# A change to a kernel

A Trainium2 kernel in Tile. Each change is traced through the code before it is run; then its result is given, and at the end why.

## The inputs

From the reference program:

~~~python
D_MODEL = 1024
BATCH = 1
SEQ = 1024
DEPTH = 1
CHUNK = 64
P_DIM = 256
SB_HEAD_DIM = 64
SB_WIDTH = 3 * D_MODEL // 8
SB_HEADS = SB_WIDTH // SB_HEAD_DIM
SB_QBLOCK = 128
ML_HEADS = 4
ML_WIDTH = 3 * D_MODEL // 8
ML_HEAD_DIM = ML_WIDTH // ML_HEADS
CONV_K = 4
SGU_WIDTH = D_MODEL - SB_WIDTH - ML_WIDTH
SGU_GROUPS = 4
SGU_GROUP_DIM = SGU_WIDTH // SGU_GROUPS
SGU_BLOCK = 128
IN_SPLITS = (SB_WIDTH, SB_WIDTH, SB_WIDTH, ML_WIDTH, ML_WIDTH, ML_WIDTH, ML_WIDTH, ML_HEADS, ML_HEADS, SGU_WIDTH, SGU_WIDTH)
N_IN = 3 * SB_WIDTH + 4 * ML_WIDTH + 2 * ML_HEADS + 2 * SGU_WIDTH
N_GROUPS = 4
EXPERTS_PER_GROUP = 8
N_EXPERTS = N_GROUPS * EXPERTS_PER_GROUP
TOP_K = 2
D_EXPERT = D_MODEL // 4
MOE_BLOCK = 512
EPS = 1e-6
kernel_name = "hymba_style_sb_mlstm_gmlp_hmoe_ple"
F32 = jnp.float32
~~~

The reference program's inputs, by name, type and shape:

~~~text
x: float32 [1, 1024, 1024]
p: float32 [1, 1, 1024, 256]
norm1_g: float32 [1, 1024]
w_in: float32 [1, 1024, 3208]
conv_w: float32 [1, 4, 768]
conv_b: float32 [1, 768]
igate_b: float32 [1, 4]
fgate_b: float32 [1, 4]
mnorm_g: float32 [1, 384]
sb_out_g: float32 [1, 384]
sgu_ln_g: float32 [1, 256]
sgu_ln_b: float32 [1, 256]
sgu_w: float32 [1, 4, 128, 128]
sgu_b: float32 [1, 4, 128]
sgu_out_g: float32 [1, 256]
w_out: float32 [1, 1024, 1024]
norm2_g: float32 [1, 1024]
router_gw: float32 [1, 1024, 4]
router_gb: float32 [1, 4]
router_ew: float32 [1, 1024, 32]
router_eb: float32 [1, 32]
w_gate: float32 [1, 32, 1024, 256]
w_up: float32 [1, 32, 1024, 256]
w_down: float32 [1, 32, 256, 1024]
ple_norm_g: float32 [1, 1024]
ple_gate_w: float32 [1, 1024, 1024]
ple_proj_w: float32 [1, 256, 1024]
final_g: float32 [1024]
~~~

## The kernel

This version passes the check below. Parts that the changes do not touch are left out, as marked.

~~~python
import math
from contextlib import ExitStack
import concourse.bass as bass
import concourse.tile as tile
from concourse import mybir
from concourse.bass import ds
from concourse.masks import make_identity
from concourse._compat import with_exitstack
F32 = mybir.dt.float32
F16 = mybir.dt.float16
I32 = mybir.dt.int32
AF = mybir.ActivationFunctionType
OP = mybir.AluOpType
AX = mybir.AxisListType
PSUM = bass.MemoryType.PSUM
DRAM = bass.MemoryType.DRAM
P = 128
S = 1024
D = 1024
NT = S // P
KT = D // P
EPS = 1e-6
SW = 64.0
ISW = 1.0 / SW
HA = 6
DA = 64
WA = HA * DA
HM = 4
DM = 96
WM = HM * DM
WU = 256
NG = 4
CQA, CKA, CVA = 0, 384, 768
CQB, CKB, CVB, COB = 1152, 1536, 1920, 2304
CUC = 2696
NE = 32
EPG = 8
DE = 256
CAP = 128
BIG = 1 << 20
ZCLAMP = 40.0
NB = WM + 8
DEBUG=0
NWST = 5
NWS2 = 5
FOUR = {mybir.EngineType.PE, mybir.EngineType.Activation, mybir.EngineType.DVE, mybir.EngineType.Pool}
@with_exitstack
def hybrid_kernel(ctx, tc, x, p, norm1_g, w_in, conv_w, conv_b, igate_b, fgate_b, mnorm_g, sb_out_g,
# ... lines 49 to 53 left out
    def pool(c, name, bufs=1, side="left", space=None):
        kw = {"space": space} if space is not None else {"side": side, "reuse_waits": "tile"}
        return c.enter_context(tc.tile_pool(name=name, bufs=bufs, **kw))
    const = pool(ctx, "const")
    dram = pool(ctx, "dram", space=DRAM)
    ps = pool(ctx, "ps", 1, space=PSUM)
    small = pool(ctx, "small", 4)
    jk = const.tile([P, D], F16, name="jk")
    turn = {}
    def bank(which, name, dt=F32, n=512):
        i = turn.get(which, 0)
        turn[which] = i + 1
        b = which[i % len(which)]
        return ps.tile([P, n], dt, tag="b" + b, name=name)
    def tap(name, view, src):
        if name in dbg:
            nc.sync.dma_start(view(dbg[name]), src)
    def rows(src, n):
        return bass.AP(tensor=src.tensor, offset=src.offset, ap=[[0, P], [1, n]])
    def rsq(ms, n, cnt, name, tag):
        a = small.tile([P, n], F32, name=name + "a", tag=tag + "a")
        nc.vector.tensor_scalar(a, ms, 1.0 / cnt, EPS, op0=OP.mult, op1=OP.add)
        r = small.tile([P, n], F32, name=name + "r", tag=tag + "r")
        nc.gpsimd.tensor_tensor(r, a, nhalf[:, :n], op=OP.pow)
        return r
    def rnorm(src, n, name, tag):
        ms = small.tile([P, 1], F32, name=name, tag=tag + "m")
        nc.scalar.activation(jk[:, :n], src, AF.Square, accum_out=ms)
        return rsq(ms, 1, n, name, tag)
    def split(hi, lo, src, scale):
        nc.scalar.activation(hi, src, AF.Copy, scale=scale)
        nc.vector.scalar_tensor_tensor(lo, src, scale, hi, op0=OP.mult, op1=OP.subtract)
    def mm3(o, a, w, first, last):
        nc.tensor.matmul(o, a[0], w[0], start=first, stop=False)
        nc.tensor.matmul(o, a[0], w[1], start=False, stop=False)
        nc.tensor.matmul(o, a[1], w[0], start=False, stop=last)
    nc.scalar.preload_act_table_set("natural_log_exp_and_others")
    nhalf = const.tile([P, 8], F32, name="nhalf")
    nc.vector.memset(nhalf, -0.5)
    ident = const.tile([P, P], F32, name="ident")
    make_identity(nc, ident)
    identh = const.tile([P, P], F16, name="identh")
    nc.vector.tensor_copy(identh, ident)
    negm = const.tile([P, P], F16, name="negm")
# ... lines 98 to 100 left out
    wmask = const.tile([P, P], F32, name="wmask")
# ... lines 102 to 104 left out
    tri = const.tile([P, P], F16, name="tri")
# ... lines 106 to 108 left out
    ones = const.tile([P, P], F16, name="ones")
    nc.vector.memset(ones, 1.0)
    one1 = const.tile([P, 1], F32, name="one1")
    nc.vector.memset(one1, 1.0)
    gy = const.tile([P, D], F32, name="gy")
    COLS = const.tile([P, 4, NT, HM], F32, name="COLS")
    gates = const.tile([P, 2, NT, HM], F32, name="gates")
    vec = const.tile([P, 64], F32, name="vec")
    zqk = dram.tile([2 * WM, S], F32, name="zqk")
    zvb = dram.tile([S, HM * (DM + 1)], F32, name="zvb")
    zob = dram.tile([S, WM], F32, name="zob")
    zyc = dram.tile([S, WU], F32, name="zyc")
    mxd = dram.tile([NT * HM, P], F32, name="mxd")
    dcd = dram.tile([NT * HM, 1], F32, name="dcd")
    hn2s = dram.tile([S, 2 * D], F16, name="hn2s")
    h2s = dram.tile([S, D], F32, name="h2s")
    pps = dram.tile([S, D], F32, name="pps")
    tab = dram.tile([S * NE, 4], I32, name="tab")
    ys = dram.tile([2 * S, D], F32, name="ys")
    arena = pool(ctx, "arena").tile([P, 36 * S], F16, name="arena")
    def view(off, shape, dt):
        n = math.prod(shape[1:]) * (1 if dt == F16 else 2)
        v = arena[:, off // 2:off // 2 + n]
        if dt != F16:
            v = v.bitcast(dt)
        if len(shape) == 3:
            v = v.rearrange("p (a b) -> p a b", b=shape[2])
        if len(shape) == 4:
            v = v.rearrange("p (a b c) -> p a b c", b=shape[2], c=shape[3])
        return v
    class Slots:
        def __init__(self, **tags):
            self.tags, self.n = tags, dict.fromkeys(tags, 0)
        def tile(self, shape, dt, tag, name=None, bufs=None):
            offs = self.tags[tag]
            self.n[tag] += 1
            return view(offs[(self.n[tag] - 1) % len(offs)], shape, dt)
# ... lines 146 to 150 left out
    def load_w(name, cols):
        n = sum(c[1] for c in cols)
        wh = wp.tile([P, KT, NB], F16, "wh")
        wl = wp.tile([P, KT, NB], F16, "wl")
        parts = []
        def fetch():
            k0 = 2 * len(parts)
            if k0 == KT:
                return
            st = wp.tile([P, 2, NB], F32, "wst")
            o = 0
            for c0, cn in cols:
                nc.sync.dma_start(st[:, :, o:o + cn],
                                  w_in[0, k0 * P:(k0 + 2) * P, c0:c0 + cn].rearrange("(k q) n -> q k n", q=P))
                o += cn
            parts.append((wh[:, k0:k0 + 2, :n], wl[:, k0:k0 + 2, :n], st[:, :, :n]))
        for _ in range(3):
            fetch()
        return wh, wl, parts, fetch
    def split_w(W):
        def lo(h, l, st):
            nc.vector.scalar_tensor_tensor(l, st, SW, h, op0=OP.mult, op1=OP.subtract)
            W[3]()
        for n in range(KT // 2):
            if n:
                lo(*W[2][n - 1])
            h, l, st = W[2][n]
            nc.scalar.activation(h, st, AF.Copy, scale=SW)
            yield
        lo(*W[2][-1])
    def proj(name, m, n, ops, halves=True):
        pz = bank("012", name)
        for k in range(KT):
            a, w = ops(k)
            mm3(pz[:m, :n], a, w, k == 0, k == KT - 1)
            if halves and k == KT // 2 - 1:
                yield None
        yield pz
    def projT(name, W, c0, m, half):
        sl = slice(half * 512, half * 512 + 512)
        return proj(name, m, 512, lambda k: ([w[:, k, c0:c0 + m] for w in W[:2]], (hTh[:, k, sl], hTl[:, k, sl])))
    def projN(name, W, n, t, halves=True):
        sl = slice(t * P, t * P + P)
        return proj(name, P, n, lambda k: ((hTh[:, k, sl], hTl[:, k, sl]), [w[:, k, :n] for w in W[:2]]), halves)
    cR = ExitStack()
    yap = pool(cR, "yap", 1, "right")
    ya = yap.tile([P, NT, WA], F32, name="ya")
    wop = pool(cR, "wop", 1, "right")
    woh = wop.tile([P, KT, D], F16, name="woh")
    wol = wop.tile([P, KT, D], F16, name="wol")
# ... lines 201 to 206 left out
    at = pool(cA, "at", 2, "right")
    vp = pool(cA, "vp", 1, "right")
    V = vp.tile([P, NT, HA, 2, DA], F16, name="V")
    def qk_out(QK, qp, kp, half):
        QH, QL, KS = QK
        A, B = slice(0, 64), slice(64, 128)
# ... lines 213 to 228 left out
    def proj_qk(j, W, QK, *halves):
        for half in halves:
            yield projT(f"pq{j}{half}", W, 0, P, half), lambda pz: qk_out(QK, pz, None, half)
            yield projT(f"pk{j}{half}", W, P, P, half), lambda pz: qk_out(QK, None, pz, half)
    def qk_tiles(j):
        if j % 2:
            return [wol[:, 2 * n:2 * n + 2] for n in range(3)]
        return [qkp.tile([P, 2, S], F16, name=f"{n}{j}", tag=n) for n in ("QH", "QL", "KS")]
    QKS = [qk_tiles(0)]
    with ExitStack() as cx:
        xp = pool(cx, "xp", 3, "right")
        g1 = xp.tile([P, D], F32, name="g1", bufs=1)
        vrow = xp.tile([64, P], F32, name="vrow", bufs=1)
        nc.vector.memset(vrow, 0.0)
        for t in range(NT):
            sl = slice(t * P, t * P + P)
            xt = xp.tile([P, D], F32, name=f"x{t}", tag="x")
            nc.sync.dma_start(xt, x[0, sl, :])
            if t == 0:
                nc.scalar.dma_start(g1, rows(norm1_g, D))
                WV = load_w("wv", [(CVA, WA)])
# ... lines 250 to 263 left out
            src = pz[:, :WA].rearrange("p (h d) -> p h d", d=DA)
            split(V[:, t, :, 0, :], V[:, t, :, 1, :], src, ISW)
            if t % 4 == 3:
                for mms, then in proj_qk(0, W0, QKS[0], t // 4):
# ... lines 268 to 281 left out
        sw = xp.tile([P, NG, P], F32, name="sw", bufs=1)
# ... lines 283 to 296 left out
    def advance(gens=side):
        for g in list(gens):
            if next(g, side) is side:
                gens.remove(g)
    def sgu(i):
        u, vt = uv[:, i, 0], uv[:, i, 1].rearrange("p (g d) -> p g d", g=NG)
        st = u2.tile([P, NG, 6], F32, name=f"st{i}", tag="st")
        mv = u2.tile([P, NG, 2], F32, name=f"mv{i}", tag="mv")
# ... lines 305 to 309 left out
        vn = wp.tile([P, NG, 64], F32, "vn")
# ... lines 311 to 320 left out
        yc = u2.tile([P, WU], F32, name=f"yc{i}", tag="yc")
        for g in range(NG):
            gs = slice(g * 64, g * 64 + 64)
            nc.vector.scalar_tensor_tensor(yc[:, gs], pm[:, gs], vec[:, 46 + g:47 + g], u[:, gs],
                                           op0=OP.add, op1=OP.mult)
# ... lines 326 to 331 left out
    def uv_out(pz, a, t):
        nc.scalar.activation(uv[:, t, a], pz[:, :WU], AF.Copy, scale=ISW)
        yield
        if a and t == NT - 1:
            nc.scalar.activation(uv, uv, AF.Gelu_apprx_tanh)
            nc.scalar.preload_act_table_set("natural_log_exp_and_others")
            side.append(sgu_all())
    def proj_uv(a, W):
        for t in range(NT):
            yield projN(f"puv{a}{t}", W, WU, t, False), lambda pz: uv_out(pz, a, t)
    def sgu_all():
        live = []
        for n in range(2 * NT + 8):
            if n % 2 == 0 and n < 2 * NT:
                live.append(sgu(n // 2))
            for g in list(live):
                if next(g, side) is side:
                    live.remove(g)
            yield
        state["sgu"] = 1
    def ob_out(pz, t):
        zr = wp.tile([P, HM * (DM + 1)], F32, "zr")[:, :WM]
        nc.vector.tensor_scalar(gates[:, :, t], pz[:, WM:WM + 8].rearrange("p (q h) -> p q h", q=2), ISW, None, op0=OP.mult)
        nc.vector.tensor_scalar(zr, pz[:, :WM], -ISW, ZCLAMP, op0=OP.mult, op1=OP.min)
        yield
        nc.scalar.activation(zr, zr, AF.Exp)
        nc.scalar.activation(zr, zr, AF.Ln, bias=one1)
        nc.scalar.activation(zr, zr, AF.Exp, scale=-1.0)
        yield
        nc.gpsimd.tensor_tensor(zr, zr, gy[:, WA:WA + WM], op=OP.mult)
# ... lines 362 to 364 left out
    def proj_ob(W):
        for t in range(NT):
            yield projN(f"pob{t}", W, WM + 8, t), lambda pz: ob_out(pz, t)
    def vb_out(pz, t):
        zr = wp.tile([P, HM, DM + 1], F32, "zr")
        nc.gpsimd.memset(zr[:, :, DM:], 1.0)
        nc.scalar.activation(zr[:, :, :DM], pz[:, :WM].rearrange("p (h d) -> p h d", h=HM), AF.Copy, scale=ISW)
        yield
        nc.sync.dma_start(zvb[t * P:(t + 1) * P, :], zr.rearrange("p h d -> p (h d)"))
    def proj_vb(W):
        for t in range(NT):
            yield projN(f"pvb{t}", W, WM, t), lambda pz: vb_out(pz, t)
    cxs = {}
    def conv_out(pz, jj, half):
        if half == 0:
            cxs[jj] = ev.tile([P, S + 3], F32, name=f"cx{jj}", tag="cx")
            nc.gpsimd.memset(cxs[jj][:, 0:3], 0.0)
        cx_ = cxs[jj]
        nc.scalar.activation(cx_[:, 3 + half * 512:3 + half * 512 + 512], pz, AF.Copy, scale=ISW)
        if half == 0:
            return
        yield
        ca = ev.tile([P, S], F32, name=f"ca{jj}", tag="ca", bufs=3)
# ... lines 388 to 393 left out
        sg = ev.tile([P, S], F32, name=f"cs{jj}", tag="ca", bufs=3)
# ... lines 395 to 397 left out
        nc.scalar.activation(sg, sg, AF.Ln, bias=one1)
        nc.scalar.activation(sg, sg, AF.Exp, scale=-1.0)
        nc.gpsimd.tensor_tensor(ca, ca, sg, op=OP.mult)
        nc.sync.dma_start(zqk[jj * P:(jj + 1) * P, :], ca)
        state["conv"] += 1
    def proj_conv(b, W):
        for j in range(3):
            for half in range(2):
                yield (projT(f"pc{3 * b + j}{half}", W, j * P, P, half),
                       lambda pz: conv_out(pz, 3 * b + j, half))
    def gate_rows():
        R = NT * HM
        gr = su.tile([R, 5, P], F32, name="gr")
        li, lf, ga, m0, nm = (gr[:, n] for n in range(5))
        e1, e2, e3 = lf, ga, m0
        gb = su.tile([R, 4], F32, name="gb")
# ... lines 414 to 416 left out
        mi = su.tile([1, 2 * R + HM], F32, name="mi")
# ... lines 418 to 438 left out
        be = mi[:, HM + R:2 * R + HM]
# ... lines 440 to 455 left out
        nc.sync.dma_start(dcd, e2[:, P - 1:P])
        nc.scalar.activation(e3, m0, AF.Exp, scale=-1.0, bias=gb[:, 2:3])
        yield
        pt = bank("012", "grc")
# ... lines 460 to 464 left out
    def w_out_all():
        def fetch(k):
            st = wp.tile([P, D], F32, "wo")
            nc.sync.dma_start(st, w_out[0, k * P:(k + 1) * P, :])
            return st
        live = [fetch(0), fetch(1)]
        for k in range(KT):
            yield
            split(woh[:, k], wol[:, k], live.pop(0), SW)
            if k + 2 < KT:
                live.append(fetch(k + 2))
    class Step:
        def __init__(self, h, i):
            self.h, self.i, self.n = h, i, (i + 1) * P
        def scores(self):
            QH, QL, KS = QKS[self.h // 2]
            h, i, n, q = self.h, self.i, self.n, self.h % 2
            tsl = slice(i * P, i * P + P)
            self.z = []
            for s0 in range(0, n, 512):
# ... lines 485 to 492 left out
        def clamp(self):
            self.w = 512 if self.n <= 512 else S
            self.zc = at.tile([P, self.w], F32, name=f"zc{self.h}{self.i}", tag=f"zc{self.w}")
            for s0, m, pz in self.z:
                nc.vector.tensor_scalar(self.zc[:, s0:s0 + m], pz[:, :m], 0.125, ZCLAMP, op0=OP.mult, op1=OP.min)
        def softplus(self):
            self.sp = at.tile([P, self.w], F32, name=f"sp{self.h}{self.i}", tag=f"sp{self.w}", bufs=1)
            nc.scalar.activation(self.sp[:, :self.n], self.zc[:, :self.n], AF.Exp)
            nc.scalar.activation(self.sp[:, :self.n], self.sp[:, :self.n], AF.Ln, bias=one1)
        def sums(self):
            n, sp = self.n, self.sp[:, :self.n]
            nc.vector.tensor_tensor_scan(sp[:, ::-1], one1.to_broadcast([P, n]), sp[:, ::-1],
                                         0.0, op0=OP.mult, op1=OP.add)
            nc.gpsimd.tensor_tensor(self.zc[:, :n], self.zc[:, :n], sp, op=OP.subtract)
        def weights(self):
            nc.scalar.activation(self.zc[:, :self.n], self.zc[:, :self.n], AF.Exp)
        def turned(self):
            h, i = self.h, self.i
            self.t = []
            for s0 in range(0, i + 1, 4):
                m = min(4, i + 1 - s0)
                pt = bank("56", f"at{h}{i}{s0}")
                for b in range(m):
                    nc.tensor.transpose(pt[:, b * P:(b + 1) * P], self.zc[:, (s0 + b) * P:(s0 + b + 1) * P], ident)
                self.t.append((m, pt))
        def high(self):
            self.a = []
            for s, (m, pt) in enumerate(self.t):
                ah = at.tile([P, 512], F16, name=f"ah{self.h}{self.i}{s}", tag="ah", bufs=3)
                nc.scalar.activation(ah[:, :m * P], pt[:, :m * P], AF.Copy)
                self.a.append(ah)
        def low(self):
            for s, (m, pt) in enumerate(self.t):
                al = at.tile([P, 512], F16, name=f"al{self.h}{self.i}{s}", tag="al", bufs=3)
                nc.vector.tensor_tensor(al[:, :m * P], pt[:, :m * P], self.a[s][:, :m * P], op=OP.subtract)
                self.a[s] = [(self.a[s][:, b * P:(b + 1) * P], al[:, b * P:(b + 1) * P]) for b in range(m)]
        def values(self):
            self.pa = bank("7", f"av{self.h}{self.i}")[:, :P].rearrange("p (l d) -> p l d", l=2)
            for sb, (ah, al) in enumerate(sum(self.a, [])):
                nc.tensor.matmul(self.pa.rearrange("p l d -> p (l d)"), ah,
                                 V[:, sb, self.h].rearrange("p l d -> p (l d)"), start=(sb == 0), stop=False)
                nc.tensor.matmul(self.pa[:, 0, :], al, V[:, sb, self.h, 0, :], start=False, stop=(sb == self.i))
        def finish(self):
            h, i = self.h, self.i
            nc.vector.tensor_reduce(ya[:, i, h * DA:(h + 1) * DA], self.pa.rearrange("p l d -> p d l"),
                                    axis=AX.X, op=OP.add)
            if h == HA - 1:
                side.append(self.norm())
        def norm(self):
            i = self.i
            r = rnorm(ya[:, i], WA, f"ra{i}", "na")
            yield
            nc.vector.scalar_tensor_tensor(ya[:, i], ya[:, i], r, gy[:, 0:WA], op0=OP.mult, op1=OP.mult)
            tap("y", lambda d: d[i * P:(i + 1) * P, 0:WA], ya[:, i])
    bc = lambda a, n: a.unsqueeze(2).to_broadcast([P, HM, n])
    v97 = lambda a: a[:, :HM * 97].rearrange("p (h d) -> p h d", d=97)
    class Rows:
        def __init__(self, c):
            self.c, self.sl, self.early = c, slice(c * P, c * P + P), c < 2
        def tile(self, shape, tag, bufs=1):
            if self.early:
                return wp.tile(shape, F32, tag)
            return m3.tile(shape, F32, name=f"{tag}{self.c}", tag=tag, bufs=bufs)
        def bank(self, which, name):
            return bank("012" if self.early else which, name)
        def load_m(self):
            c, sl = self.c, self.sl
            self.qk = m2.tile([DM, 2 * HM, P], F32, name=f"qk{c}", tag="qk")
            nc.sync.dma_start(self.qk, zqk.rearrange("(a c) s -> c a s", c=DM)[:, :, sl])
            self.WT = m2.tile([P, HM, P], F32, name=f"WT{c}", tag="WT")
            nc.sync.dma_start(self.WT, bass.AP(tensor=mxd.tensor, offset=mxd.offset + c * HM * P,
                                               ap=[[0, P], [P, HM], [1, P]]))
            self.va = m2.tile([P, HM, DM + 1], F32, name=f"va{c}", tag="va")
            nc.sync.dma_start(self.va.rearrange("p h d -> p (h d)"), zvb[sl, :])
            self.sg = m2.tile([P, WM], F32, name=f"sg{c}", tag="sg")
            nc.sync.dma_start(self.sg, zob[sl, :])
        def load_y(self):
            self.yc = self.tile([P, WU], "ycl", 2)
            nc.sync.dma_start(self.yc, zyc[self.sl, :])
        def load_x(self):
            self.xt = o2.tile([P, D], F32, name=f"xr{self.c}", tag="xr")
            nc.sync.dma_start(self.xt, x[0, self.sl, :])
        def chunk(self):
            self.decay()
            yield
            self.scores()
            yield
            self.reads()
            yield
            self.state()
            self.scale()
            yield
            self.gated()
            T[self.c + 2].load_m()
        def decay(self):
            for h in range(HM):
                nc.vector.scalar_tensor_tensor(self.WT[:, h], self.WT[:, h], COLS[:, 0, self.c, h:h + 1], wmask,
                                               op0=OP.add, op1=OP.min)
            nc.scalar.activation(self.WT, self.WT, AF.Exp)
        def scores(self):
            c, qk = self.c, self.qk
            pS = self.bank("2", f"pS{c}")
            for h in range(HM):
                nc.tensor.matmul(pS[:, h * P:(h + 1) * P], qk[:, HM + h], qk[:, h], start=True, stop=True)
            if c < NT - 1:
                pk = self.bank("3", f"pkt{c}")
                for h in range(HM):
                    nc.tensor.transpose(pk[:, h * DM:(h + 1) * DM], qk[:, HM + h], ident[:DM, :DM])
            self.Pm = self.tile([P, HM, P], "Pm")
            nc.vector.tensor_tensor(self.Pm, pS.rearrange("p (h t) -> p h t", t=P), self.WT, op=OP.mult)
            if c < NT - 1:
                self.kt = self.tile([P, HM * DM], "kt")
                nc.scalar.activation(self.kt, pk[:, :HM * DM], AF.Copy)
                self.vw = self.tile([P, HM, DM + 1], "vw")
                nc.gpsimd.tensor_tensor(self.vw, self.va, bc(COLS[:, 1, c], DM + 1), op=OP.mult)
        def reads(self):
# ... lines 609 to 612 left out
            nd = self.tile([P, HM, DM + 1], "nd")
            if c:
                pi = self.bank("5", f"pi{c}")
                for h in range(HM):
                    nc.tensor.matmul(pi[:, h * 97:(h + 1) * 97], self.qk[:, h], Cst[:, h], start=True, stop=True)
                nc.vector.tensor_tensor(nd, v97(pi), bc(COLS[:, 2, c], DM + 1), op=OP.mult)
                nc.vector.tensor_tensor(nd, nd, v97(pn), op=OP.add)
            else:
                nc.vector.tensor_copy(nd, v97(pn))
            dn = small.tile([P, HM], F32, name=f"dn{c}", tag="dn")
            nc.vector.scalar_tensor_tensor(dn, nd[:, :, DM], -1.0, COLS[:, 3, c], op0=OP.mult, op1=OP.max)
            nc.vector.tensor_tensor(dn, dn, nd[:, :, DM], op=OP.max)
            rd = small.tile([P, HM], F32, name=f"rd{c}", tag="rd")
            nc.vector.reciprocal(rd, dn)
            self.hh = m2.tile([P, HM, DM], F32, name=f"hh{c}", tag="hh")
            nc.vector.tensor_tensor(self.hh, nd[:, :, 0:DM], bc(rd, DM), op=OP.mult)
            tap("hb_raw", lambda d: d[self.sl, :].rearrange("q (h d) -> q h d", d=DM), self.hh)
            self.ms = small.tile([P, HM], F32, name=f"msm{c}", tag="ms4")
            for h in range(HM):
                nc.scalar.activation(jk[:, :DM], self.hh[:, h], AF.Square, accum_out=self.ms[:, h:h + 1])
        def state(self):
            c = self.c
            if c == NT - 1:
                return
            pc = self.bank("3", f"pcs{c}")
            for h in range(HM):
# ... lines 639 to 642 left out
            else:
                for h in range(HM):
                    nc.vector.scalar_tensor_tensor(Cst[:, h], Cst[:, h], DC[:, c, h:h + 1], pc[:DM, h * 97:(h + 1) * 97],
                                                   op0=OP.mult, op1=OP.add)
        def scale(self):
            self.rm = rsq(self.ms, HM, DM, f"rm{self.c}", "nm")
            self.yb = self.hh.rearrange("p h d -> p (h d)")
            nc.vector.tensor_tensor(self.yb, self.yb, self.sg, op=OP.mult)
        def gated(self):
            nc.vector.tensor_tensor(self.hh, self.hh, bc(self.rm, DM), op=OP.mult)
            hf = self.yb
            tap("y", lambda d: d[self.sl, WA:WA + WM], hf)
        def turned(self):
            t = self.c
            self.yT = o2.tile([P, 2, KT, P], F16, name=f"yT{t}", tag="yT")
            pts = []
            for a, y in enumerate((ya[:, t], self.yb)):
                pt = bank("67", f"yt{t}{a}")
                for b in range(3):
                    nc.tensor.transpose(pt[:, b * P:(b + 1) * P], y[:, b * P:(b + 1) * P], ident)
                nc.tensor.transpose(pt[:, 3 * P:], self.yc[:, a * P:(a + 1) * P], ident)
                pts.append(pt.rearrange("p (k t) -> p k t", t=P))
            for a, pt in enumerate(pts):
                split(self.yT[:, 0, 4 * a:4 * a + 4], self.yT[:, 1, 4 * a:4 * a + 4], pt, 1.0)
        def out_mm(self, nh, j0=0, j1=KT):
            ns = slice(nh * 512, nh * 512 + 512)
            if j0 == 0:
                self.po = bank("01", f"po{self.c}{nh}")
            for j, k in list(enumerate(KMAP))[j0:j1]:
                mm3(self.po, (self.yT[:, 0, j], self.yT[:, 1, j]), (woh[:, k, ns], wol[:, k, ns]), j == 0, j == KT - 1)
        def residual(self, nh):
            t = self.c
            if nh == 0:
                self.h2 = o3.tile([P, D], F32, name=f"h2{t}", tag="h2")
            ns = slice(nh * 512, nh * 512 + 512)
            nc.vector.scalar_tensor_tensor(self.h2[:, ns], self.po, ISW, self.xt[:, ns], op0=OP.mult, op1=OP.add)
            if nh:
                if t < NT - 1:
                    nc.sync.dma_start(h2s[self.sl, :], self.h2)
                tap("h2", lambda d: d[self.sl, :], self.h2)
                self.r = rnorm(self.h2, D, f"ro{t}", "no")
        def normed(self):
            t = self.c
            nc.vector.scalar_tensor_tensor(self.xt, self.h2, self.r, g2, op0=OP.mult, op1=OP.mult)
            self.hl = o2.tile([P, 2, D], F16, name=f"hl{t}", tag="hl")
            nc.scalar.activation(self.hl[:, 0], self.xt, AF.Copy)
            eng = nc.vector if t == NT - 1 else nc.gpsimd
            eng.tensor_tensor(self.hl[:, 1], self.xt, self.hl[:, 0], op=OP.subtract)
            eng = nc.gpsimd if t == NT - 1 else nc.sync
            eng.dma_start(hn2s[self.sl, :], self.hl.rearrange("p a n -> p (a n)"))
        def hidden(self):
            t = self.c
            self.hT = o2.tile([P, 2, KT, P], F16, name=f"h2T{t}", tag="h2T", bufs=1)
            for a in range(2):
                pt = bank("67", f"h2t{t}{a}", F16, 1024)
                for k in range(KT):
                    nc.tensor.transpose(pt[:, k * P:(k + 1) * P], self.hl[:, a, k * P:(k + 1) * P], identh)
                (nc.vector.tensor_copy if a and t < NT - 1 else nc.scalar.copy)(self.hT[:, a], pt.rearrange("p (k t) -> p k t", t=P))
        def logits(self):
            t = self.c
            pr = self.pr = bank("2", f"pr{t}")[:, :72].rearrange("p (a n) -> p a n", a=2)
            for k in range(KT):
                nc.tensor.matmul(pr.rearrange("p a n -> p (a n)"), self.hT[:, 0, k], wr[:, k].rearrange("p a n -> p (a n)"),
                                 start=(k == 0), stop=False)
                nc.tensor.matmul(pr[:, 0, :], self.hT[:, 1, k], wr[:, k, 0], start=False, stop=(k == KT - 1))
        def route(self):
            t = self.c
            ls = small.tile([P, 36], F32, name=f"ls{t}", tag="ls")
            nc.vector.tensor_reduce(ls, self.pr.rearrange("p a n -> p n a"), axis=AX.X, op=OP.add)
            lt = small.tile([P, 36], F32, name=f"lt{t}", tag="lt")
            nc.vector.scalar_tensor_tensor(lt, ls, ISW, rb, op0=OP.mult, op1=OP.add)
            tap("lg", lambda d: d[self.sl, :], lt)
            sm = self.sm = lambda n, name, dt=F32: small.tile([P, n], dt, name=f"{name}{t}", tag=name)
            gl, el = lt[:, 0:4], lt[:, 4:36]
            gm = sm(1, "gm")
            nc.vector.tensor_reduce(gm, gl, axis=AX.X, op=OP.max)
            gx = sm(4, "gx")
            nc.vector.tensor_scalar(gx, gl, gm, None, op0=OP.subtract)
            gs = sm(1, "gs")
            nc.scalar.activation(gx, gx, AF.Exp, accum_out=gs)
            eq = sm(4, "eq")
            nc.vector.scalar_tensor_tensor(eq, gl, gm, wi, op0=OP.is_equal, op1=OP.mult)
            top = sm(1, "top")
            nc.vector.tensor_reduce(top, eq, axis=AX.X, op=OP.max)
            nc.vector.tensor_scalar(eq, eq, top, -1e30, op0=OP.is_lt, op1=OP.mult)
            em = sm(NE, "em")
            nc.vector.tensor_tensor(em.rearrange("p (g e) -> p g e", e=EPG), el.rearrange("p (g e) -> p g e", e=EPG),
                                    eq.unsqueeze(2).to_broadcast([P, 4, EPG]), op=OP.add)
            mx = sm(8, "mx")
            nc.vector.max(mx, em)
            ix = sm(8, "ix", mybir.dt.uint32)
            nc.vector.max_index(ix, mx, em)
            dx = sm(1, "dx")
            nc.vector.tensor_tensor(dx, mx[:, 1:2], mx[:, 0:1], op=OP.subtract)
            nc.scalar.activation(dx, dx, AF.Exp)
            xf = sm(2, "xf")
            nc.vector.tensor_copy(xf, ix[:, 0:2])
            self.M = [sm(NE, "M1"), sm(NE, "M2")]
            for k in range(2):
                nc.vector.tensor_scalar(self.M[k], ei, xf[:, k:k + 1], None, op0=OP.is_equal)
            self.Mh = sm(NE, "Mh", F16)
            nc.vector.tensor_tensor(self.Mh, self.M[0], self.M[1], op=OP.add)
            dn = sm(1, "den")
            nc.vector.scalar_tensor_tensor(dn, dx, 1.0, gs, op0=OP.add, op1=OP.mult)
            nc.vector.reciprocal(dn, dn)
            nc.vector.tensor_scalar(vf32[:, t, 0, 2:3], dn, ISW, None, op0=OP.mult)
            nc.vector.scalar_tensor_tensor(vf32[:, t, 1, 2:3], dx, ISW, dn, op0=OP.mult, op1=OP.mult)
        def slots(self, which="2"):
            t, sm, M = self.c, self.sm, self.M
            pp_ = bank(which, f"ppos{t}")[:, :NE]
            nc.tensor.matmul(pp_, tri, self.Mh, start=True, stop=False)
            nc.tensor.matmul(pp_, ones, Macc, start=False, stop=True)
            nc.vector.tensor_tensor(Macc, Macc, self.Mh, op=OP.add)
            slot = sm(NE, "slot")
            nc.vector.scalar_tensor_tensor(slot, pp_, float(NE), ei, op0=OP.mult, op1=OP.add)
            sf = sm(2, "sf")
            for k in range(2):
                nc.vector.scalar_tensor_tensor(M[k], M[k], 1.0, slot, op0=OP.mult, op1=OP.mult, accum_out=sf[:, k:k + 1])
            si = sm(2, "si", I32)
            for k in range(2):
                nc.gpsimd.tensor_copy(si[:, k:k + 1], sf[:, k:k + 1])
                s_ = nc.gpsimd.indirect_dma_start(
                    out=tab, out_offset=bass.IndirectOffsetOnAxis(ap=si[:, k:k + 1], axis=0),
                    in_=vals[:, t, k, :], in_offset=None)
                for o in sc:
                    tc.declare_no_dep(s_.ins, o.ins, reason="distinct rows")
                sc.append(s_)
    def projections():
# ... lines 771 to 778 left out
        W = load_w(*jobs[0][:2])
        for _ in split_w(W):
# ... lines 781 to 796 left out
        for n, job in enumerate(jobs):
# ... lines 798 to 802 left out
            W = nxt
    KMAP = (0, 1, 2, 6, 3, 4, 5, 7)
    T = [Rows(c) for c in range(NT)]
    with tc.manual_schedule(engines=FOUR):
        todo = projections()
        NJ, NS, LAG = 88, HA * NT, 8
        steps = [Step(h, i) for h in range(HA) for i in (0, 7, 1, 6, 2, 5, 3, 4)]
        done = 0
        def stage(s, *fns):
            if 0 <= s < NS:
                for f in fns:
                    getattr(steps[s], f)()
        m2, wo = None, w_out_all()
        for s in range(NS + LAG):
            if state["sgu"] and state["wvb"]:
# ... lines 818 to 820 left out
            if m2 is None and state["conv"] == 6 and state["gates"]:
                cU.close()
                cL.close()
                cM = ExitStack()
                m2 = pool(cM, "m2", 2)
                for t in range(2):
                    T[t].load_m()
                    T[t].load_y()
                DC = m2.tile([DM, NT, HM], F32, name="DC", bufs=1)
                Cst = m2.tile([DM, HM, DM + 1], F32, name="Cst", bufs=1)
                nc.sync.dma_start(DC, bass.AP(tensor=dcd.tensor, offset=dcd.offset, ap=[[0, DM], [1, HM * NT]])
                                  .rearrange("p (s h) -> p s h", h=HM))
                first = s
            if m2 is not None and s - first in (1, 3):
                side.append(T[(s - first) // 2].chunk())
            for g in fresh:
# ... lines 837 to 848 left out
            want = min(NJ, int(NJ * (s + 1) / (NS + LAG - 2)))
            if done < want:
                next(todo)
                done += 1
            stage(s - 6, "values")
            while done < want:
                next(todo)
                done += 1
            stage(s - 4, "turned")
            stage(s, "scores")
            advance(quick)
            if DEBUG:
                print(s, done, state, m2 is not None, wo is None)
        while side:
            advance()
# ... lines 864 to 868 left out
    m3 = pool(cM, "m3", 1)
    cO = ExitStack()
    o2 = pool(cO, "o2", 2, "right")
    lo = pool(cO, "lo", 1, "right")
    o3 = pool(cO, "o3", 2, "right")
    g2 = lo.tile([P, D], F32, name="g2")
    wr = lo.tile([P, KT, 2, 36], F16, name="wr")
    rb = lo.tile([P, 36], F32, name="rb")
    T[0].load_x()
    T[1].load_x()
    nc.gpsimd.dma_start(g2, rows(norm2_g, D))
    wrs = view(65536, [P, KT, 36], F32)
    nc.sync.dma_start(wrs[:, :, 0:4], router_gw[0].rearrange("(k q) n -> q k n", q=P))
    nc.sync.dma_start(wrs[:, :, 4:36], router_ew[0].rearrange("(k q) n -> q k n", q=P))
    split(wr[:, :, 0], wr[:, :, 1], wrs, SW)
    nc.gpsimd.dma_start(rb[:, 0:4], rows(router_gb, 4))
    nc.gpsimd.dma_start(rb[:, 4:36], rows(router_eb, 32))
    fill = view(69632, [P, NE * S // P // 4, 4], I32)
    nc.gpsimd.memset(fill, 0)
    nc.gpsimd.memset(fill[:, :, 0:2], BIG)
    for a in range(4):
        nc.gpsimd.dma_start(tab.rearrange("(a q r) c -> a q r c", q=P, a=4)[a], fill)
    wi = lo.tile([P, 4], F32, name="wi")
    nc.gpsimd.iota(wi, pattern=[[-1, 4]], base=4, channel_multiplier=0, allow_small_or_imprecise_dtypes=True)
    ei = lo.tile([P, NE], F32, name="ei")
    nc.gpsimd.iota(ei, pattern=[[1, NE]], base=0, channel_multiplier=0, allow_small_or_imprecise_dtypes=True)
    vals = lo.tile([P, NT, 2, 4], I32, name="vals")
# ... lines 896 to 900 left out
    Macc = lo.tile([P, NE], F16, name="Macc")
# ... lines 902 to 904 left out
    class Expert:
        def __init__(self, e, w, wst, g, wx=None, tb=None, xg=None):
            self.e, self.w, self.wst, self.g, self.wx, self.tb, self.xg = e, w, wst, g, wx, tb, xg
            self.st = [None] * 3
        def fetch(self, wst, a):
            if a < 2:
                st = wst.tile([P, KT, DE], F32, name=f"gst{self.e}{a}", tag="wst")
            else:
                st = wst.tile([P, 2, D], F32, name=f"dst{self.e}", tag="wst")
            nc.sync.dma_start(st, self.w[a].rearrange("(k q) n -> q k n", q=P))
            self.st[a] = st
        def split_g(self, a):
            if a == 0:
                self.gw = [self.g.tile([P, KT, 2 * DE], F16, name=f"g{p_}{self.e}", tag=f"g{p_}") for p_ in "hl"]
            cs = slice(a * DE, (a + 1) * DE)
            split(self.gw[0][:, :, cs], self.gw[1][:, :, cs], self.st[a], SW)
        def split_d(self):
            self.dw = [self.wx.tile([P, 2, D], F16, name=f"d{p_}{self.e}", tag=f"d{p_}") for p_ in "hl"]
            split(self.dw[0], self.dw[1], self.st[2], SW)
        def gather(self):
            nc.gpsimd.indirect_dma_start(
                out=self.xg.rearrange("p a k n -> p (a k n)"), out_offset=None, in_=hn2s,
                in_offset=bass.IndirectOffsetOnAxis(ap=self.tb[:, 0:1], axis=0),
                bounds_check=S - 1, oob_is_err=False)
        def turned(self):
            self.xT = self.wx.tile([P, 2, KT, P], F16, name=f"xT{self.e}", tag="xT")
            for a in range(2):
                pt = bank("01", f"xt{self.e}{a}", F16, 1024)
                for k in range(KT):
                    nc.tensor.transpose(pt[:, k * P:(k + 1) * P], self.xg[:, a, k], identh)
                (nc.vector.tensor_copy if a else nc.scalar.copy)(self.xT[:, a], pt.rearrange("p (k t) -> p k t", t=P))
        def up(self):
            self.pg = bank("23", f"pg{self.e}")
            for k in range(KT):
                mm3(self.pg, (self.xT[:, 0, k], self.xT[:, 1, k]), (self.gw[0][:, k], self.gw[1][:, k]), k == 0, k == KT - 1)
        def act(self):
            sg_ = self.wx.tile([P, DE], F32, name=f"sgl{self.e}", tag="sgl", bufs=1)
            nc.scalar.activation(sg_, self.pg[:, :DE], AF.Silu, scale=ISW)
            self.hm = self.wx.tile([P, DE], F32, name=f"hm{self.e}", tag="hm")
            nc.vector.scalar_tensor_tensor(self.hm, self.pg[:, DE:], ISW, sg_, op0=OP.mult, op1=OP.mult)
        def hidden(self):
            ph = bank("4", f"ph{self.e}")
            for k in range(2):
                nc.tensor.transpose(ph[:, k * P:(k + 1) * P], self.hm[:, k * P:(k + 1) * P], ident)
            self.hT = self.wx.tile([P, 2, 2, P], F16, name=f"hT{self.e}", tag="hT")
            split(self.hT[:, 0], self.hT[:, 1], ph[:, :2 * P].rearrange("p (k t) -> p k t", t=P), 1.0)
        def down(self):
            self.pd = []
            for nh in range(2):
                ns = slice(nh * 512, nh * 512 + 512)
                pd = bank("56", f"pd{self.e}{nh}")
                for k in range(2):
                    mm3(pd, (self.hT[:, 0, k], self.hT[:, 1, k]), (self.dw[0][:, k, ns], self.dw[1][:, k, ns]),
                        k == 0, k == 1)
                self.pd.append(pd)
        def scaled(self):
            self.yo = self.wx.tile([P, D], F32, name=f"yo{self.e}", tag="yo")
            for nh, pd in enumerate(self.pd):
                nc.scalar.activation(self.yo[:, nh * 512:nh * 512 + 512], pd, AF.Copy, scale=self.tb.bitcast(F32)[:, 2:3])
        def scatter(self):
            s_ = nc.gpsimd.indirect_dma_start(
                out=ys, out_offset=bass.IndirectOffsetOnAxis(ap=self.tb[:, 1:2], axis=0),
                in_=self.yo, in_offset=None, bounds_check=2 * S - 1, oob_is_err=False)
            if self.e != "o":
                for o in ysc:
                    tc.declare_no_dep(s_.ins, o.ins, reason="distinct rows")
                ysc.append(s_)
        def run(self):
            for a in range(3):
                self.fetch(self.wst, a)
                if a < 2:
                    self.split_g(a)
                else:
                    self.split_d()
            self.gather()
            for f in (self.turned, self.up, self.act, self.hidden, self.down, self.scaled, self.scatter):
                f()
    E = [Expert(e, (w_gate[0, e], w_up[0, e], w_down[0, e]), wst, gpool) for e in range(NE)]
    pst = wst.tile([P, 2, D], F32, name="pjs", tag="wst")
# ... lines 984 to 988 left out
    def feed(pools):
        for w in pools:
            if todo:
                e, a = todo.pop(0)
                E[e].fetch(w, a)
    feed([wst] * 3)
    pin = wst.tile([P, NT, 2 * P], F32, name="pin", tag="wst")
    nc.sync.dma_start(pin, p[0, 0].rearrange("(t q) n -> q t n", q=P))
    pw = gpool.tile([P, 2, 2, D], F16, name="pj", tag="gh")
    class Embed:
        def __init__(self, t):
            self.t, self.pd = t, {}
        def turned(self):
            t = self.t
            ptr = bank("4", f"ptr{t}")
            for k in range(2):
                nc.tensor.transpose(ptr[:, k * P:(k + 1) * P], pin[:, t, k * P:(k + 1) * P], ident)
            self.pT = view(65536 + t * 1024, [P, 2, 2, P], F16)
            split(self.pT[:, 0], self.pT[:, 1], ptr[:, :2 * P].rearrange("p (k t) -> p k t", t=P), 1.0)
        def mm(self, nh):
            ns = slice(nh * 512, nh * 512 + 512)
            pd = self.pd[nh] = bank("35", f"ppd{self.t}{nh}")
            for k in range(2):
                mm3(pd, (self.pT[:, 0, k], self.pT[:, 1, k]), (pw[:, 0, k, ns], pw[:, 1, k, ns]), k == 0, k == 1)
        def out(self, nh):
            if nh == 0:
                self.po = m2.tile([P, D], F32, name=f"ppo{self.t}", tag="qk")
            nc.scalar.activation(self.po[:, nh * 512:nh * 512 + 512], self.pd[nh], AF.Copy, scale=ISW)
            if nh:
                nc.scalar.dma_start(pps[self.t * P:(self.t + 1) * P, :], self.po)
    U = [Embed(t) for t in range(NT)]
    done = [0]
    def embed(n):
        for _ in range(n):
            i = done[0]
            done[0] += 1
            if i < 2 * NT:
                U[i // 2].mm(i % 2)
            if i:
                U[(i - 1) // 2].out((i - 1) % 2)
            if i % 2 == 0 and i // 2 + 1 < NT:
                U[i // 2 + 1].turned()
    def at_(c, f, *a):
        if 0 <= c < NT:
            getattr(T[c], f)(*a)
    cnt = const.tile([1, NE], F32, name="cnt")
    mxi = const.tile([1, 1], I32, name="mxi")
    cnti = const.tile([1, NE], I32, name="cnti")
    mxc = const.tile([1, 1], F32, name="mxc")
    zero = const.tile([P, 1], F16, name="zero")
    tabs = const.tile([P, NE, 4], I32, name="tabs")
    def counts():
        pcn = bank("2", "pcn")[:, :NE]
        nc.tensor.matmul(pcn, ones, Macc, start=True, stop=True)
        nc.vector.tensor_copy(cnt, pcn[0:1])
        nc.vector.tensor_scalar(zero, Macc[:, 0:1], 0.0, None, op0=OP.mult)
        nc.vector.tensor_reduce(mxc, cnt, axis=AX.X, op=OP.max)
        nc.vector.tensor_copy(cnti, cnt)
        nc.vector.tensor_copy(mxi, mxc)
        nc.gpsimd.dma_start(tabs, tab[0:P * NE].rearrange("(q e) c -> q e c", e=NE))
    with tc.manual_schedule(engines=FOUR):
        T[0].turned()
        T[2].decay()
        T[2].load_y()
        for s in range(2, NT + 1):
            at_(s - 3, "residual", 1)
            at_(s, "scores")
            at_(s - 1, "turned")
            at_(s + 1, "load_y")
            if s == 3:
                split(pw[:, 0], pw[:, 1], pst, SW)
                feed([wst])
            at_(s - 2, "out_mm", 0)
            at_(s - 3, "normed")
            if s > 2:
                at_(s - 1, "load_x")
            at_(s, "reads")
            at_(s - 4, "hidden")
            at_(s - 2, "residual", 0)
            at_(s - 2, "out_mm", 1)
            at_(s, "state")
            at_(s, "scale")
            at_(s, "gated")
            at_(s - 5, "slots")
            at_(s + 1, "decay")
            at_(s - 4, "logits")
            at_(s - 4, "route")
            at_(s + 2, "load_m")
            if s == 5:
                E[0].split_g(0)
                feed([wst])
            if s == 6:
                E[0].split_g(1)
                feed([wst])
        n = NT - 1
        T[n - 1].residual(1)
        U[0].turned()
        T[n].out_mm(0)
        T[n - 1].normed()
        T[n - 3].slots()
        T[n - 2].hidden()
        T[n].residual(0)
        T[n].out_mm(1, 0, 4)
# ... lines 1092 to 1097 left out
        T[n].normed()
        embed(2)
        T[n - 1].logits()
        T[n].hidden()
        T[n - 1].route()
        nc.gpsimd.dma_start(h2s[T[n].sl, :], T[n].h2)
        T[n].logits()
        embed(1)
        T[n - 1].slots("01")
        T[n].route()
        embed(1)
        T[n].slots("01")
        counts()
        embed(2 * NT - 3)
    cO.close()
    cM.close()
    cR.close()
    hp3 = pool(ctx, "hp3", 3, "right")
    fg = hp3.tile([P, D], F32, name="fg", bufs=1)
    g3 = hp3.tile([P, D], F32, name="g3", bufs=1)
# ... lines 1118 to 1122 left out
    NX = 3
    xgs = [xgp.tile([P, 2, KT, P], F16, name=f"xg{i}") for i in range(NX)]
    for xg in xgs:
        nc.vector.tensor_copy(xg.rearrange("p a k n -> p (a k n)"), zero.to_broadcast([P, 2 * D]))
    def at_e(e, f, *a):
        if 0 <= e < NE:
            getattr(E[e], f)(*a)
    over = nc.values_load(mxi, min_val=0, max_val=S)
    with tc.If(over > CAP):
        with tc.tile_pool(name="ovc", bufs=1, side="right") as ovc:
            with tc.For_i(0, NE) as e:
                with tc.For_i(1, S // CAP) as b:
                    n_e = nc.values_load(cnti[:, ds(e, 1)], min_val=0, max_val=S)
                    with tc.If(n_e > b * CAP):
                        tb = ovc.tile([P, 4], I32, name="tbo")
# ... lines 1138 to 1145 left out
    def load_h3(t):
        h3 = hp3.tile([P, D], F32, name=f"h3{t}", tag="h3")
        (nc.sync if t > 2 else nc.scalar).dma_start(h3, h2s[t * P:(t + 1) * P, :])
        h3s.append(h3)
# ... lines 1150 to 1153 left out
    def gate_w(nh):
        pg_.append([gpool.tile([P, KT, 2 * DE], F16, name=f"pg{a}{nh}", tag=f"g{a}") for a in "hl"])
        for n in range(2):
            cs = slice(n * DE, (n + 1) * DE)
            split(pg_[-1][0][:, :, cs], pg_[-1][1][:, :, cs], pst[2 * nh + n], SW)
    with tc.manual_schedule(engines=FOUR):
        nc.scalar.activation(jk[:, :1], U[-1].pT[:, 0, 1, -1:], AF.Silu)
        E[0].turned()
        E[1].split_g(0)
        E[0].split_d()
        E[1].split_g(1)
        for e in range(NE + 2):
# ... lines 1166 to 1169 left out
            at_e(e, "act")
            at_e(e + 1, "turned")
            at_e(e, "hidden")
            at_e(e + 2, "split_g", 0)
# ... lines 1174 to 1180 left out
            if e == NE - 3:
                for n in range(4):
                    st = ws2.tile([P, KT, DE], F32, name=f"pgs{n}", tag="wst")
# ... lines 1184 to 1191 left out
    class Gate:
        def __init__(self, t):
            self.t, self.sl = t, slice(t * P, t * P + P)
        def load(self):
            t = self.t
            if t >= 3:
                load_h3(t)
            self.h3 = h3s[t]
            self.pq = g5.tile([P, D], F32, name=f"pq{t}", tag="pq", bufs=3)
            nc.sync.dma_start(self.pq, pps[self.sl, :])
            self.y0 = g5.tile([P, 2, D], F32, name=f"y0{t}", tag="y0", bufs=3)
            nc.sync.dma_start(self.y0, ys.rearrange("(k s) n -> s k n", k=2)[self.sl])
        def add(self):
            for a in range(2):
                nc.vector.tensor_tensor(self.h3, self.h3, self.y0[:, a], op=OP.add)
            tap("h3", lambda d: d[self.sl, :], self.h3)
            self.r = rnorm(self.h3, D, f"rg{self.t}", "n3")
        def norm(self):
            self.hn = g5.tile([P, D], F32, name=f"hn{self.t}", tag="hn")
            nc.vector.scalar_tensor_tensor(self.hn, self.h3, self.r, g3, op0=OP.mult, op1=OP.mult)
        def turned(self):
            t = self.t
            self.hT = g5.tile([P, 2, KT, P], F16, name=f"h3T{t}", tag="h3T")
            for k0 in range(0, KT, 4):
                pt = bank("01", f"h3t{t}{k0}")
                for k in range(4):
                    nc.tensor.transpose(pt[:, k * P:(k + 1) * P], self.hn[:, (k0 + k) * P:(k0 + k + 1) * P], ident)
                split(self.hT[:, 0, k0:k0 + 4], self.hT[:, 1, k0:k0 + 4], pt.rearrange("p (k t) -> p k t", t=P), 1.0)
        def mm(self, nh):
            if nh == 0:
                self.gt = g5.tile([P, D], F32, name=f"gt{self.t}", tag="gt")
            self.pg = bank("2356", f"pgt{self.t}{nh}")
            for k in range(KT):
                mm3(self.pg, (self.hT[:, 0, k], self.hT[:, 1, k]), (pg_[nh][0][:, k], pg_[nh][1][:, k]), k == 0, k == KT - 1)
        def gate(self, nh):
            ns = slice(nh * 512, nh * 512 + 512)
            nc.scalar.activation(self.gt[:, ns], self.pg, AF.Tanh, scale=0.5 * ISW)
            nc.vector.scalar_tensor_tensor(self.gt[:, ns], self.gt[:, ns], 1.0, self.pq[:, ns], op0=OP.add, op1=OP.mult)
            nc.vector.scalar_tensor_tensor(self.h3[:, ns], self.gt[:, ns], 0.5, self.h3[:, ns], op0=OP.mult, op1=OP.add)
        def out(self):
            r = rnorm(self.h3, D, f"rf{self.t}", "n4")
            nc.vector.scalar_tensor_tensor(self.gt, self.h3, r, fg, op0=OP.mult, op1=OP.mult)
            nc.sync.dma_start(out[0, self.sl, :], self.gt)
    G = [Gate(t) for t in range(NT)]
    def at_g(t, f, *a):
        if 0 <= t < NT:
            getattr(G[t], f)(*a)
    G[0].load()
    G[1].load()
    with tc.manual_schedule(engines=FOUR):
        at_g(0, "add")
        at_g(0, "norm")
        at_g(0, "turned")
        at_g(1, "add")
        at_g(1, "norm")
        for t in range(NT + 1):
            at_g(t + 2, "load")
            at_g(t - 1, "gate", 1)
            at_g(t, "mm", 0)
            at_g(t - 1, "out")
            at_g(t + 2, "add")
            at_g(t + 1, "turned")
            at_g(t, "gate", 0)
            at_g(t, "mm", 1)
            at_g(t + 2, "norm")
_INS = ['x', 'p', 'norm1_g', 'w_in', 'conv_w', 'conv_b', 'igate_b', 'fgate_b', 'mnorm_g', 'sb_out_g',
# ... lines 1258 to 1260 left out
_OUTS = [((1, 1024, 1024), 'float32')]
def kernel(**inputs):
# ... lines 1263 to 1269 left out
    for name in _INS:
        a = _np.ascontiguousarray(inputs[name])
        arrays[f"in_{name}_dram"] = a
        args.append(nc.dram_tensor(f"in_{name}_dram", a.shape, _mybir.dt.from_np(a.dtype), kind="ExternalInput").ap())
    for i, (shape, dtype) in enumerate(_OUTS):
        dt = _mybir.dt.from_np(_np.dtype(dtype))
        args.append(nc.dram_tensor(f"out_{i}_dram", shape, dt, kind="ExternalOutput").ap())
# ... lines 1277 to 1279 left out
    got = tuple(r.results[0][f"out_{i}_dram"] for i in range(len(_OUTS)))
    return got[0]
~~~

## The check

Each version is built for the chip and then run in the instruction-level simulator with its race detector on. The run must end, and the outputs must be finite and agree with the reference within bounds. A version can fail by a data race, a semaphore race, a deadlock, NaN or inf, wrong values, a read of memory that it has not written, or a refusal by the build. The simulator fills memory that was never written with NaN and refuses most reads of bytes that still belong to an earlier tile. Tile gives a tile its slot at its first write; tiles of one tag take their slots in the order in which the code first writes them, while other ready work may be reordered; a deadlock over slots is found when the kernel is built.

## Change 1, to the kernel above

~~~diff
--- before.py
+++ after.py
@@ -1003,7 +1003,7 @@
             ptr = bank("4", f"ptr{t}")
             for k in range(2):
                 nc.tensor.transpose(ptr[:, k * P:(k + 1) * P], pin[:, t, k * P:(k + 1) * P], ident)
-            self.pT = view(65536 + t * 1024, [P, 2, 2, P], F16)
+            self.pT = view(65536 + t % 4 * 1024, [P, 2, 2, P], F16)
             split(self.pT[:, 0], self.pT[:, 1], ptr[:, :2 * P].rearrange("p (k t) -> p k t", t=P), 1.0)
         def mm(self, nh):
             ns = slice(nh * 512, nh * 512 + 512)
@@ -1011,17 +1011,20 @@
             for k in range(2):
                 mm3(pd, (self.pT[:, 0, k], self.pT[:, 1, k]), (pw[:, 0, k, ns], pw[:, 1, k, ns]), k == 0, k == 1)
         def out(self, nh):
-            if nh == 0:
-                self.po = m2.tile([P, D], F32, name=f"ppo{self.t}", tag="qk")
-            nc.scalar.activation(self.po[:, nh * 512:nh * 512 + 512], self.pd[nh], AF.Copy, scale=ISW)
-            if nh:
-                nc.scalar.dma_start(pps[self.t * P:(self.t + 1) * P, :], self.po)
+            ns = slice(nh * 512, nh * 512 + 512)
+            po = view(69632 + nh * 2048, [P, 512], F32)
+            nc.scalar.activation(po, self.pd[nh], AF.Copy, scale=ISW)
+            nc.scalar.dma_start(pps[self.t * P:(self.t + 1) * P, ns], po)
     U = [Embed(t) for t in range(NT)]
     done = [0]
+    EM = (0, 0, 0, 0, 0, 1, 1, 1, 1, 1)
+    EN = (0, 0, 0, 0, 0, 0, 0, 0, 0, 0)
     def embed(n):
         for _ in range(n):
             i = done[0]
             done[0] += 1
+            if i > 2 * NT:
+                return
             if i < 2 * NT:
                 U[i // 2].mm(i % 2)
             if i:
@@ -1058,7 +1061,10 @@
             if s == 3:
                 split(pw[:, 0], pw[:, 1], pst, SW)
                 feed([wst])
+            if s == 4:
+                U[0].turned()
             at_(s - 2, "out_mm", 0)
+            embed(EM[s])
             at_(s - 3, "normed")
             if s > 2:
                 at_(s - 1, "load_x")
@@ -1066,6 +1072,7 @@
             at_(s - 4, "hidden")
             at_(s - 2, "residual", 0)
             at_(s - 2, "out_mm", 1)
+            embed(EN[s])
             at_(s, "state")
             at_(s, "scale")
             at_(s, "gated")
@@ -1082,7 +1089,6 @@
                 feed([wst])
         n = NT - 1
         T[n - 1].residual(1)
-        U[0].turned()
         T[n].out_mm(0)
         T[n - 1].normed()
         T[n - 3].slots()
@@ -1102,13 +1108,12 @@
         T[n - 1].route()
         nc.gpsimd.dma_start(h2s[T[n].sl, :], T[n].h2)
         T[n].logits()
-        embed(1)
         T[n - 1].slots("01")
         T[n].route()
-        embed(1)
+        embed(2)
         T[n].slots("01")
         counts()
-        embed(2 * NT - 3)
+        embed(2 * NT + 1)
     cO.close()
     cM.close()
     cR.close()
~~~

### Trace

1. The diff, hunk by hunk.
   - `Embed.turned`: the arena offset of `pT` becomes `65536 + t % 4 * 1024`, so four slots replace eight.
   - `Embed.out`: the `m2` tile of tag `qk` is replaced by two fixed arena views at `69632 + nh * 2048`. Each half gets its own scalar-queue DMA into a 512-column half of `pps`.
   - `EM` and `EN` are new tables, and `embed` gains a return for `i > 2 * NT`.
   - Chunk loop: `U[0].turned()` at s == 4 (bank 4), and `embed(EM[s])` after `out_mm` 0 (banks 3 and 5).
   - Chunk loop: `embed(EN[s])` after `out_mm` 1.
   - Tail: the old `U[0].turned()` is removed, and the embed counts become 2, 2 and 2*NT + 1.

2. Arena bytes. The arena holds 36 * 1024 F16 = 73,728 bytes per partition. `pT` takes 2*2*128 F16 = 1,024 bytes, so the slots span 65,536 to 69,632. The `po` views take 512 F32 = 2,048 bytes each: 69,632 to 71,680 and 71,680 to 73,728. The last one ends exactly at the arena's end. `view` doubles the F16 count for F32, so 1,024 F16 elements bitcast to 512 F32. Both fit.

3. Do the new views overlap live data? `wrs` is 8*36*4 = 1,152 bytes from 65,536, read by a split before the loop. `fill` is 64*4*4 = 1,024 bytes from 69,632, read by the four `tab` DMAs. The views belong to one tracked tile, so a later write at those bytes waits for those reads. `pT` of t = 4 overwrites t = 0's slot. Its `turned` is emitted at i = 6, while U[0]'s matmuls are at i = 0 and 1, so the readers come earlier in the code. The `po` half nh = 0 is rewritten one token later, after its DMA was emitted. Ordinary tracked WAR waits cover these.

4. Counts. `EM` and `EN` have ten entries and s runs from 2 to 8, so indexing is legal. `EM` gives one step at s = 5, 6, 7 and 8, hence i = 0 to 3. The tail gives i = 4, 5, then 6, 7, then up to 17 more. At i = 16 the last `out` (U[7], half 1) runs, and i = 17 returns. All sixteen matmul halves and all sixteen output halves are emitted once. The old total was 2+1+1+13 = 17, i = 0 to 16, which agrees.

5. Operands. `pw` is split at s == 3, before the first `mm` at s = 5. `pT` of U[0] is written at s == 4, and `pin` was loaded before the loop. `ptr` on bank 4 is read by `split` directly after its transposes. Half-column `pps` writes are plain DMAs of 2,048-byte rows. `jk[:, :1]` with `U[-1].pT` reads slot 3, last written for t = 7. Nothing uninitialised appears.

6. Banks. `ps` has one buffer, with tags `b0` to `b7`. `mm` takes `bank("35", ...)`, and only `Embed` advances that turn counter: i = 0 gets bank 3, i = 1 bank 5, i = 2 bank 3, i = 3 bank 5. Each `pd` is read by `out`, called in the next `embed` trip: `U[(i - 1) // 2].out((i - 1) % 2)`. Previously this whole sequence stood after the last chunk. Now chunks 5 to 7 sit between `mm` and `out`. Who else uses these banks? `scores` takes `self.bank("3", f"pkt{c}")`, `state` takes `self.bank("3", f"pcs{c}")`, and `reads` takes `self.bank("5", f"pi{c}")`. Since `early` is only c < 2, these names hold for c = 5, 6 and 7.

7. Trip s = 5 by hand.
   - `scores(5)` writes `pkt5` on bank 3, and `kt5` is copied from it on ScalarE.
   - `out_mm(3, 0)` uses banks 0/1.
   - `embed(1)`, i = 0: U[0].`mm(0)` takes bank 3 after the `kt5` copy, which is emitted earlier. `out` is not called because i is 0. U[1].`turned` uses bank 4.
   - `reads(5)`: `pi5` on bank 5, free of embed tiles so far.
   - `state(5)`: c = 5 < 7, so `pcs5` must be written on bank 3. The slot still belongs to `ppd00`, whose only evacuation is U[0].`out(0)`.

8. Where is that evacuation? `out(0)` is emitted at s = 6, inside `embed(1)` with i = 1. By code order, ScalarE has before it, among others, the `decay(6)` exponential and the `kt6` copy of `scores(6)`. The `kt6` copy reads `pkt6`, which TensorE writes after `pcs5` in its order, and which also needs bank 3. The loop is:
   - TensorE `pcs5` waits for the release of `ppd00`;
   - the release waits for ScalarE `out(0)`;
   - `out(0)` stands behind the `kt6` copy;
   - the `kt6` copy waits for TensorE `pkt6`;
   - `pkt6` stands behind `pcs5`.
   
   VectorE closes the loop as well: the `Cst` update in `state(5)` needs `pcs5`, and the `decay(6)` operations that feed ScalarE's exponential follow it.

9. Could a reorder break the loop? The block is `tc.manual_schedule(engines=FOUR)`, covering PE, Activation, DVE and Pool. The evident purpose of that block and the staggered calls is to keep the written order on these engines. The Trainium skill says the ScalarE queue is strict FIFO and that matmuls start and complete in program order, so the chip itself will not lift `out(0)` over the copy. Tag order also forbids `pcs5` from taking bank 3 before `ppd00`. Only a scheduler free to hoist `out(0)` would escape.

10. The same fault elsewhere. At s = 6, i = 1 puts `ppd01` on bank 5, and `reads(6)` then wants bank 5 for `pi6`, while `out(1)` is emitted at s = 7. At s = 7, `ppd10` on bank 3 meets no `pcs7`, since c = 7 returns and `pk` is skipped. The unseen `pn` bank in `reads` and the omitted lines 1092 to 1097 cannot remove the wait at s = 5.

11. Weighing. Arena space, slot reuse, embed counts and values all hold. The bank-3 tile held across `state(5)` and `scores(6)` makes a cycle on every schedule that keeps the written engine order. Slot waits are resolved when the kernel is built, so the expected first failure is a deadlock found by the build. A pass would require the ScalarE evacuation to be moved ahead, which the manual schedule makes unlikely.

Verdict before the run: it deadlocks (chance of passing: 4 in 100).

### Result

The version deadlocked.

~~~text
DeadlockException: Deadlock detected!
Tile sg7_5594 (needed by I-5595, InstDMACopy from kernel.py::568) is waiting for a slot of tag 'sg' of pool 'm2' (bufs=2); all of that tag's slots are held by sg5_5103, sg6_5336.
Tile ycl7_5638 (needed by I-5639, InstDMACopy from kernel.py::571) is waiting for a slot of tag 'ycl' of pool 'm3' (bufs=2); all of that tag's slots are held by ycl5_5144, ycl6_5377.
Tile xr5_5679 (needed by I-5680, InstDMACopy from kernel.py::574) is waiting for a slot of tag 'xr' of pool 'o2' (bufs=2); all of that tag's slots are held by xr3_5181, xr4_5421.
Tile pcs5_5496 (needed by I-5497, InstMatmult from kernel.py::639) is waiting for a slot of tag 'b3' of pool 'ps' (bufs=1); all of that tag's slots are held by ppd00_5404.
If the tiles on a line above must be live at the same time, raise bufs= for their tag or give some of them another tag.
  line 1282, in kernel: with _tile.TileContext(nc) as tc:
~~~

## Trying a fix

Steps 7 and 8 found this fault: `pcs5_5496` waits for tag `b3`, held by `ppd00_5404`, whose `out(0)` comes too late. Each half must be evacuated before `state` or `reads` wants its bank. An odd embed step between `reads` and `state`, through `EN`, supplies that, also for step 10's bank 5.

~~~diff
--- before.py
+++ after.py
@@ -1019,5 +1019,5 @@
     done = [0]
     EM = (0, 0, 0, 0, 0, 1, 1, 1, 1, 1)
-    EN = (0, 0, 0, 0, 0, 0, 0, 0, 0, 0)
+    EN = (0, 0, 0, 0, 0, 1, 1, 1, 1, 1)
     def embed(n):
         for _ in range(n):
~~~

Even steps take bank 3 after `kt` is copied; the odd step in the same trip emits their `out` before `state`. Odd steps take bank 5 after `reads`, and the next trip's even step emits their `out` before the next `reads`. The loop now runs i = 0 to 7 and the tail 8 to 16, then returns. `pT` slots still see readers first. The left-out lines, `pn` and 1092 to 1097, are the remaining risk, a small one. Chance of passing: 86 in 100.

The patched version passed the check.

The run confirms that an odd embed step between `reads` and `state` frees bank 3 in time; the patched version was not run on a chip. The patch cures the fault and keeps the interleaving, with eight loop steps where the change had four. The part for bank 5 was not tested alone. The forecast's "the next trip's even step" does not hold for i = 7: the loop ends at s = 8, and the tail's first `embed(2)`, at i = 8, emits that `out`.

## Why change 1 failed

One slot per bank tag, and the written order of the `manual_schedule` block, decide the case: a tile's last reader must not stand, in the written order, behind work that needs the next tile of its tag. The rule is in the code and the message. Before the change every `embed` call stood after the last chunk, so no `pkt`, `pcs` or `pi` tile asked for bank 3 or 5 between an `mm` and its `out`.

On a chip. The build stops while the instructions are being ordered, so no program exists and nothing reaches a chip.

The trace in hindsight. The verdict was right, and steps 7 and 8 decided it. One phrase is too wide: step 6, "these names hold for c = 5, 6 and 7". For c = 7 only `pi7` exists, since `if c < NT - 1` drops `pkt7` and `state` returns; step 10 puts that right. The counts recount correctly: 17 embed trips that emit work (i = 0 to 16), arena end 73,728 bytes. The result settles step 9's doubt: the scheduler did not hoist `out(0)`. Step 10's second hold, `ppd01` against `pi6`, was not reached in the failing build. In the patched version `out(1)` is written at s = 6 before `reads(6)`, so that hold is gone too. The `pT` slots and `po` views stay in the patched version, which supports steps 2 and 3.

To carry over. When a matmul whose evacuation is written one trip later is moved into a manually scheduled loop, list every tile that takes the same single-slot PSUM tag between the two calls, and check that the evacuation does not stand behind work that needs them.
